# A change to a kernel

A Trainium2 kernel in Tile. Each change is traced through the code before it is run; then its result is given, and at the end why.

## The inputs

From the reference program:

~~~python
D_MODEL = 1024
BATCH = 1
SEQ = 1024
DEPTH = 2
HEAD_DIM = 64
DSW_GROUPS = ((128, 1), (512, 4), (2048, 16))
DSW_HEADS_PER_GROUP = 4
DSW_HEADS = DSW_HEADS_PER_GROUP * len(DSW_GROUPS)
SB_HEADS = D_MODEL // (4 * HEAD_DIM)
W_A = DSW_HEADS * HEAD_DIM
W_B = SB_HEADS * HEAD_DIM
OUT_A = DSW_HEADS_PER_GROUP * HEAD_DIM
OUT_B = W_B
N_IN = 3 * W_A + 3 * W_B + 2 * D_MODEL
BLOCK = 128
D_FF = 2816
CONV_WIDTH = 3
RMS_EPS = 1e-6
kernel_name = "hybrid_dilated_stickbreaking_gated_block"
_drawn_inputs = setup_inputs
def setup_inputs(seed: int = 0) -> dict:
    key = jax.random.key(seed)
    ks = jax.random.split(key, 12)
    f32 = jnp.float32
    x = jax.random.normal(ks[0], (BATCH, SEQ, D_MODEL), f32)
    norm1 = 1.0 + 0.05 * jax.random.normal(ks[1], (DEPTH, D_MODEL), f32)
    w_in = jax.random.normal(ks[2], (DEPTH, D_MODEL, N_IN), f32) * D_MODEL ** -0.5
    b_gate = 0.01 * jax.random.normal(ks[3], (DEPTH, 2 * D_MODEL), f32)
    w_br = jax.random.normal(ks[4], (DEPTH, OUT_A + OUT_B, D_MODEL), f32) * OUT_A ** -0.5
    w_o = jax.random.normal(ks[5], (DEPTH, D_MODEL, D_MODEL), f32) * D_MODEL ** -0.5
    norm2 = 1.0 + 0.05 * jax.random.normal(ks[6], (DEPTH, D_MODEL), f32)
    w_up = jax.random.normal(ks[7], (DEPTH, D_MODEL, 2 * D_FF), f32) * D_MODEL ** -0.5
    conv_w = jax.random.normal(ks[8], (DEPTH, CONV_WIDTH, D_FF), f32) * CONV_WIDTH ** -0.5
    conv_b = 0.01 * jax.random.normal(ks[9], (DEPTH, D_FF), f32)
    w_down = jax.random.normal(ks[10], (DEPTH, D_FF, D_MODEL), f32) * D_FF ** -0.5
    norm_f = 1.0 + 0.05 * jax.random.normal(ks[11], (D_MODEL,), f32)
    return {"x": x, "norm1": norm1, "w_in": w_in, "b_gate": b_gate, "w_br": w_br, "w_o": w_o,
            "norm2": norm2, "w_up": w_up, "conv_w": conv_w, "conv_b": conv_b, "w_down": w_down,
            "norm_f": norm_f}
def setup_inputs(seed=0):
    import zlib
    import numpy as np
    out = dict(_drawn_inputs(seed))
    spreads = {}
    factors = {'b_gate': 25.687, 'conv_b': 7.577}
    for name, (base, spread) in spreads.items():
        noise = np.random.default_rng([zlib.crc32(name.encode()), seed]).standard_normal(out[name].shape)
        drawn = base * np.exp(spread * noise) if base else spread * noise
        out[name] = __import__('jax').numpy.asarray(drawn.astype(out[name].dtype))
    for name, factor in factors.items():
        out[name] = (out[name] * factor).astype(out[name].dtype)
    return out
~~~

## The kernel

This version passes the check below. Parts that the changes do not touch are left out, as marked.

~~~python
from contextlib import nullcontext
import concourse.bass as bass
import concourse.tile as tile
from concourse import mybir
from concourse._compat import with_exitstack
from concourse.masks import make_identity
F32 = mybir.dt.float32
F32R = mybir.dt.float32r
I32 = mybir.dt.int32
BF16 = mybir.dt.bfloat16
AF = mybir.ActivationFunctionType
ALU = mybir.AluOpType
PSUM = bass.MemoryType.PSUM
DRAM = bass.MemoryType.DRAM
P = 128
T = 1024
D = 1024
KD = D // P
HF = 512
# ... lines 20 to 30 left out
NRAW = 2
# ... lines 32 to 40 left out
SECOND = 0.35
LOW = 66
RATE = (1.03, 1.17, 1.27, 1.32)
RATE_N = 0.75
RATE_T = 0.58
EARLY = 5
LEAD = 6
# ... lines 48 to 54 stand in the diff
FAR_JOIN = 6
TWICE = 2
def f32(ap):
    return ap.bitcast(F32)
@with_exitstack
def trunk_kernel(ctx, tc, x, norm1, w_in, b_gate, w_br, w_o, norm2, w_up, conv_w, conv_b, w_down, norm_f, out, depth=None, probe=None):
    nc = tc.nc
# ... lines 62 to 65 left out
    sb = ctx.enter_context(tc.tile_pool(name="sb", bufs=1))
    ps = ctx.enter_context(tc.tile_pool(name="ps", bufs=2, space=PSUM))
    dr = ctx.enter_context(tc.tile_pool(name="dr", bufs=1, space=DRAM))
# ... lines 69 to 80 left out
    def masks():
# ... lines 82 to 87 left out
        pool.affine_select(over[:, HF - P : HF], over[:, HF - P : HF], [[-1, P]], ALU.is_gt, 1.0, base=0, channel_multiplier=1)
# ... lines 89 to 94 left out
        LAST["base"] = dve.tensor_tensor(base2, t[1], t[0], ALU.add).ins.name
    g1 = cp.tile([P, 1, KD], F32, name="g1")
    g2 = cp.tile([P, 1, KD], F32, name="g2")
    bg = cp.tile([P, 1, 16], F32, name="bg")
    cw = cp.tile([P, 3, NF], F32, name="cw")
    cb = cp.tile([P, 1, NF], F32, name="cb")
    g0 = cp.tile([P, KD], F32, name="g0")
# ... lines 102 to 107 stand in the diff
    sk = [dr.tile([2, 2, 64, T], F32, name=f"sk{i}") for i in range(4)]
    sq = [dr.tile([2, 2, 64, T], F32, name=f"sq{i}") for i in range(4)]
    sv = [dr.tile([P, n, KD, P], F32, name=f"sv{n}") for n in (4, 2, 2)]
    dn = [dr.tile([4, T], F32, name=f"dn{i}") for i in range(2)]
    fd = dr.tile([4, T], F32, name="fd")
    def bank(tag, name):
        return ps.tile([P, 512], F32, tag=tag, name=name)
    def small(name, dtype=F32):
        return sb.tile([P, 512], dtype, tag="pt", bufs=PT, name=name)
    def big(name, dtype=F32):
        return sb.tile([P, 2, T], dtype, tag="e8", bufs=6, name=name)
    def quarter(name, dtype=F32, c=HF):
        return sb.tile([P, 2048 // c, c], dtype, tag="xa", bufs=4, name=name)
    def split(hi, lo, src, turn=None, behind=None):
        one = act.copy(hi, src)
        if behind:
            tc.add_manual_dep(one.ins, behind[0], NO_SYNC, reason="behind")
        if turn == "is":
            LAST["act"] = one.ins.name
        elif turn == "waits" and "act" in LAST:
            tc.add_manual_dep(one.ins, LAST["act"], NO_SYNC, reason="in turn")
        LAST["hi"] = one.ins.name
        two = dve.tensor_tensor(lo, src, f32(hi), ALU.subtract)
        if behind:
            tc.add_manual_dep(two.ins, behind[1], NO_SYNC, reason="behind")
        if turn == "is":
            LAST["dve"] = two.ins.name
        return two
    def weights(src, cols, place=None, eng=None):
        per = 512 // cols
        got = []
        src = src.rearrange("(k p) n -> p k n", p=P)
        for r in range(0, KD, per):
            raw = sb.tile([P, per, cols], F32, tag="wr", bufs=NRAW, name="w_raw")
            nc.sync.dma_start(raw, src[:, r : r + per, :])
            if place:
                hi, lo = (x.rearrange("p (k c) -> p k c", c=cols)[:, r : r + per, :] for x in place)
            else:
                hi = sb.tile([P, per, cols], F32R, tag="wh", bufs=4, name="w_hi")
                lo = sb.tile([P, per, cols], F32R, tag="wl", bufs=4, name="w_lo")
            if eng:
                eng.tensor_copy(hi, raw)
                LAST.setdefault("pools", []).append(pool.tensor_tensor(lo, raw, f32(hi), ALU.subtract).ins.name)
            else:
                split(hi, lo, raw)
            got += [(hi[:, i, :], lo[:, i, :]) for i in range(per)]
        return got
    def product(o, pairs, first=True, last=True, share=False):
        n = len(pairs)
        quantum = 2 * 512 // o.shape[-1]
        for i, ((lh, ll), (rh, rl)) in enumerate(pairs):
            pe.matmul(o, lh, rh, start=(first and i == 0), stop=False, skip_group_check=share)
            pe.matmul(o, lh, rl, start=False, stop=False, skip_group_check=share)
            pe.matmul(o, ll, rh, start=False, stop=(last and i == n - 1), skip_group_check=share)
            if i % quantum == quantum - 1 and i < n - 1:
                yield
    def drive(side, main, ratio, lead=0):
        due = 0.0
        for _ in range(lead):
            next(main, 0)
        for _ in side:
            due += ratio
            while due >= 1.0:
                due -= 1.0
                if next(main, 0) == 0:
                    due = -1e9
        for _ in main:
            pass
    def abreast(*gens):
        gens = list(gens)
        while gens:
            for g in list(gens):
                if next(g, 0) == 0:
# ... lines 181 to 183 left out
    def relay(*units, primed=False):
        if not primed:
            next(units[0])
        for i, u in enumerate(units):
            if i + 1 < len(units):
                next(units[i + 1])
            yield from u
    class Dense:
        def __init__(self):
            self.main, self.plain, self.seven, self.done = [], [], [], set()
            self.side, self.later, self.hooks = [], {}, []
            self.now = self.nxt = None
            self.due, self.count = 0.0, 0
            self.started = False
# ... lines 198 to 203 stand in the diff
                return [name, gen, seven, 0]
            if self.plain:
                return [None, self.plain.pop(0), False, 0]
            if self.seven and self.started:
                return [None, self.seven.pop(0), True, 0]
            return None
        def ready(self, unit, most=1):
            while most and unit[3] < (READY if unit[2] else 1):
                next(unit[1])
                unit[3] += 1
                most -= 1
        def prime(self, most):
            if self.nxt is None:
                self.nxt = self.choose()
            self.ready(self.nxt, most)
        def at(self, ahead, f):
            self.later.setdefault(self.count + ahead, []).append(f)
        def aside(self):
            if self.side and self.side[0][0] <= self.done:
                self.side.pop(0)[1]()
        def fetch(self):
            def there(i):
                return i < 16 and {"N11" if i else "N10", f"1{i // 8}", f"2{i // 8}"} <= self.done
            def there_v(i):
                return i < 16 and self.near == 4 and {"v1", "v2"} <= self.done
            def row(j):
                return j < 16 and f"K{j // 4}" in self.done and self.rows >= j - 3
            def row_v(j):
                return j < self.b and self.free[3 - j % 4] >= j // 4
            def whole(v):
                return v < 4 and self.b == 16 and self.rows == 16 and {f"K{4 + v}", f"V{4 + v}"} <= self.done and self.near >= v
# ... lines 235 to 245 left out
            while self.kq < self.scored + 2 and there(self.kq):
                fetch_kq(self.kq)
                self.at(LEAD_T if self.kq > 1 else LEAD - 2 * self.kq, lambda i=self.kq: self.done.add(f"F{i}"))
                self.kq += 1
            while self.v < self.applied + 4 and there_v(self.v):
                fetch_v(self.v)
                self.v += 1
        def share(self):
# ... lines 254 to 259 stand in the diff
            while True:
                if self.now is None:
                    self.now, self.nxt = self.nxt or self.choose(), None
                    if self.now is None:
                        return bool(self.later) and self.share()
                    self.ready(self.now, READY)
                    if self.now[2] and not self.started:
                        while self.side:
                            n = len(self.side)
                            self.aside()
                            assert len(self.side) < n, (self.side, self.done)
                        self.started = True
                        self.begin()
                if self.nxt is None:
# ... lines 274 to 276 left out
                word = next(self.now[1], 0)
# ... lines 278 to 282 left out
                elif word == "turn" or not self.now[2]:
# ... lines 284 to 305 left out
        def finish(self):
            while self.step():
                pass
# ... lines 309 to 311 left out
    def attend(dense, items):
        late = None
        for i, (name, first, rest, rate, make) in enumerate(items):
            if i == 0:
                dense.until(first)
# ... lines 317 to 325 left out
            for m, (t, p) in enumerate(micro):
                seq.append(t)
                if m == 0 and late:
                    seq.append(late)
                if m >= 1:
                    seq.append(micro[m - 1][1])
# ... lines 332 to 336 left out
            def begin():
                nonlocal pending, nxt, nmicro
# ... lines 339 to 342 left out
            if pending or i + 1 == len(items):
                seq.append(late)
# ... lines 345 to 347 left out
            for j, f in enumerate(seq):
# ... lines 349 to 364 left out
            if nxt:
                for f in nxt:
                    f()
                    if name[0] == "T":
# ... lines 369 to 373 left out
    H = [[None, None], [None, None]]
    def h_part(n, k):
        return H[n][0][:, k, :], H[n][1][:, k, :]
    def new_h(n):
        H[n] = [
            sb.tile([P, KD, HF], F32R, tag=f"hh{n}", name=f"hh{n}"),
            sb.tile([P, KD, HF], F32R, tag=f"hl{n}", name=f"hl{n}"),
        ]
    X = [None, None]
    def xc(n, e, sub=slice(0, HF)):
        return X[n][e // 4][:, e % 4, sub]
    def x_move(n, out):
        for h in range(2):
            there = xs[n][:, 4 * h : 4 * h + 4, :]
            nc.sync.dma_start(*((there, X[n][h]) if out else (X[n][h], there)))
    def x_in(n, h):
        if h == 0:
            X[n] = [None, None]
        X[n][h] = quarter(f"x{n}")
        nc.sync.dma_start(X[n][h], xs[n][:, 4 * h : 4 * h + 4, :])
    ACC = [None, None]
    def norm_add(n, e, first=False):
        if first:
            ACC[n] = sb.tile([P, HF], F32, tag="ql", bufs=2, name="nrm")
        acc = ACC[n]
        sq = acc if first else small("sq")
        act.activation(sq, xc(n, e), AF.Square)
        if not first:
            dve.tensor_tensor(acc, acc, sq, ALU.add)
    def gain_in(n, e):
        x = xc(n, e)
        act.mul(x, x, g1[:, 0, e : e + 1])
    def table(func, after):
        junk = sb.tile([P, 1], F32, tag="junk", name="junk")
        return act.activation(junk, after, func, bias=eps[:, 0:1], scale=0.0)
    S, B = {}, {}
    def kept_f32(n, e):
        i = e % 4
        if n == 0 or e < 2:
            if e % 2 == 0:
                B[n, e] = sb.tile([P, 2, HF], F32, **(dict(tag="ql", bufs=2) if n else dict(tag="p4", bufs=4)), name="b_f32")
                B[n, e], B[n, e + 1] = B[n, e][:, 0, :], B[n, e][:, 1, :]
        elif e < 7:
            B[n, e] = small("b_f32")
        else:
            B[n, e] = sb.tile([P, HF], F32, tag="bias", name="b_f32")
        return B[n, e]
    RAW = {}
    def raw_h(n):
        for k in range(2):
            x = quarter("h_raw") if n else big("h_raw").rearrange("p a (b c) -> p (a b) c", c=HF)
            RAW[n, k] = x
    def new_s(t):
        hi, lo = big("t_hi", F32R), big("t_lo", F32R)
        S[t] = [tuple(x.rearrange("p a (b c) -> p (a b) c", c=HF)[:, i, :] for x in (hi, lo)) for i in range(4)]
    def first_sum():
        new_s(3)
        for i in range(4):
            s3 = small("s3")
            dve.tensor_tensor(s3, B[0, 4 + i], B[0, i], ALU.subtract)
            split(*S[3][i], s3)
            yield
    def norm(n, gain, tag, then=None, keep=False, raw=False):
        acc = ACC[n]
        ss = sb.tile([P, 8], F32, tag="ss", bufs=2, name="ss")
        yield
        tot = bank(tag, "nrm_t")
        for c in range(4):
            pe.matmul(tot[:, c : c + 1], acc[:, c * P : (c + 1) * P], ones, start=True, stop=True, skip_group_check=True)
        yield
        act.activation(ss[:, 0:4], tot[:, 0:4], AF.Sqrt, bias=eps[:, 0:1], scale=1.0 / D)
# ... lines 445 to 448 left out
        rb = bank(tag, "nrm_b")
# ... lines 450 to 453 left out
        if raw:
            raw_h(n)
        for e in range(KD):
            hf = kept_f32(n, e) if keep else RAW[n, e // 4][:, e % 4, :] if raw else small("hf")
            with tc.high_priority(offset=AHEAD) if keep and n else nullcontext():
                dve.scalar_tensor_tensor(hf, xc(n, e), gain[:, e : e + 1], rb, ALU.mult, ALU.mult)
                hi, lo = H[n][0][:, e, :], H[n][1][:, e, :]
                act.copy(hi, hf)
                LAST["h"] = dve.tensor_tensor(lo, hf, f32(hi), ALU.subtract).ins.name
            if e < KD - 1:
                yield
    R = {}
    def new_v(name):
        return [sb.tile([P, 4, 4, P], F32R, tag="ql", bufs=2, name=name) for _ in range(2)]
    def values_part(vt, w, ms):
        for m in ms:
            o = bank("ps", "v_ps")
            for j in range(2):
                t = 2 * m + j
                n, c = t // 4, t % 4
                tok = slice(c * P, (c + 1) * P)
                pairs = []
                for k in range(KD):
                    hh, hl = h_part(n, k)
                    pairs.append(((hh[:, tok], hl[:, tok]), w[k]))
                yield from product(o[:, j * 256 : (j + 1) * 256], pairs)
# ... lines 480 to 490 left out
    def keep_kq(c, n, u, hi, lo):
        there = (sq if c else sk)[u // 2][:, :, :, n * HF : (n + 1) * HF]
        for x, src in enumerate((hi, lo)):
# ... lines 494 to 502 left out
    def kq_half(c, w, n):
        o = bank("ps", "kq_ps"[c:])
        yield from product(o, [(w[k], h_part(n, k)) for k in range(KD)])
        hi, lo = small("kq_h", F32R), small("kq_l", F32R)
# ... lines 507 to 510 left out
    def head(l, dense=None):
# ... lines 512 to 538 left out
        pe.matmul(o, ql, k, start=False, stop=True, skip_group_check=True)
    def parts(src, n, name):
        hi, lo = small(name + "h", F32R), small(name + "l", F32R)
        with tc.high_priority(offset=AHEAD):
# ... lines 543 to 546 left out
        for i, (vals, to, at) in enumerate(todo):
            pe.matmul(o[:, to], vals, part_[0][:, at], start=(first and i == 0), stop=False, skip_group_check=True)
        for i, (vals, to, at) in reversed(list(enumerate(todo))):
# ... lines 550 to 553 left out
        with tc.high_priority(offset=AHEAD):
            act.copy(tmp[0:64, :n], o[64:128, :])
            dve.tensor_tensor(dst, o[0:64, :], tmp[0:64, :n], ALU.add)
    SCANS = []
# ... lines 558 to 561 left out
            R["slots"] = sb.tile([P, 4, 2, 256], F32R, tag="xa", bufs=4, name="slots")
# ... lines 563 to 582 left out
    def stick_item(dense, u, qp):
        q, k, v = R["slots"][:, qp], R["kv"][:, 0, :], R["kv"][:, 1, :]
        pr, s = divmod(u, 2)
        rows, st, shared, left = {}, {}, {}, []
        def score(a):
            L = P * (2 * qp + a + 1)
# ... lines 589 to 610 left out
        def scans(most):
            while SCANS and most:
                most -= 1
                _, bt, sv, c0, c1, L = SCANS.pop(0)
# ... lines 615 to 633 left out
        def apply(kb):
            first = kb == 2 * qp
# ... lines 636 to 652 left out
    def near_item(dense, pr, s):
# ... lines 654 to 656 left out
            R["on"] = sb.tile([P, 2, T], F32, tag="xa", bufs=4, name="on")
        slot = 2 * pr + s
        q, kv, on, st = R["slots"], R["kvn", slot], R["on"], R["st0", pr]
        k, v = kv[:, 0, :], kv[:, 1, :]
        got, shared = {}, {}
        def score(m):
            if m == 0:
                shared["bias"] = sb.tile([P, 512], F32, tag="bias", name="bias0")
                dve.tensor_scalar(shared["bias"][:, 0:256], base0, SLOPES[slot], None, ALU.mult)
# ... lines 666 to 678 left out
                dve.tensor_tensor_reduce(pp, zz, shared["bias"][:, c:256], 1.0, 3e38, ALU.add, ALU.min, nm)
# ... lines 680 to 682 left out
        def turn(i, some):
            tp = bank("t", "t0")
            w = 0
            for kb, bs in some:
                for b in bs:
                    col = 256 * (b % 4) + (P if b == kb else 0)
# ... lines 689 to 727 left out
    def fetch_kq(i):
# ... lines 729 to 731 left out
        t, there = R["kq", i % 2], tk[i // 8][i // 4 % 2, :, i % 4]
        with tc.high_priority(offset=AHEAD):
# ... lines 734 to 739 left out
    def far_item(dense, pr, s, r, share):
        i = 8 * pr + 4 * s + r
        slot = 2 * pr + s
# ... lines 743 to 747 left out
        def score():
            if r == 0:
                bias = share["bias"] = sb.tile([P, 2, 256], F32, tag="bias", name="bias1")
                dve.tensor_scalar(bias[:, 0, :], base0, 4.0 * SLOPES[4 + slot], None, ALU.mult)
                dve.tensor_scalar(bias[:, 1, :], base2, 4.0 * SLOPES[8 + slot], None, ALU.mult)
            bias = share["bias"]
# ... lines 754 to 782 left out
        def apply(g):
# ... lines 784 to 790 left out
            if r % 2 == 1 and g == 1:
                if R["ot", pr] is None:
                    R["ot", pr] = sb.tile([P, T], F32, tag="ot", name="ot")
# ... lines 794 to 843 left out
    def join(dense, pr):
        on, ot = R["on"], R["ot", pr]
        def sent(step):
            first, second = R["fx", pr]
            for n in range(2):
# ... lines 849 to 851 left out
                if step == 0:
                    one = dve.tensor_tensor(second[:, half], second[:, half], ot[:, half], ALU.mult)
                elif step == 1:
                    one = dve.tensor_tensor(mine, mine, first[:, half].rearrange("p (r j) -> p r j", r=4), ALU.mult)
                else:
                    one = dve.tensor_tensor(mine, mine, far, ALU.add)
# ... lines 858 to 864 left out
        other = ot.rearrange("p (r n j) -> p n r j", r=4, n=2)
# ... lines 866 to 880 left out
    def yields(one):
        for k in ("red", "dve"):
            if k in LAST:
                tc.add_manual_dep(one.ins, LAST[k], NO_SYNC, reason="in turn")
    def piece(src, turn=None, behind=None):
        hi = sb.tile([P, 512], F32R, tag="wh", bufs=4, name="w_hi")
        lo = sb.tile([P, 512], F32R, tag="wl", bufs=4, name="w_lo")
# ... lines 888 to 897 left out
    def block_sums(dense, l):
        b12, b22, b11, b21 = (lambda i, n=n, k=k: RAW[n, k][:, i, :] for n in range(2) for k in range(2))
        room = {}
# ... lines 901 to 907 left out
        def sum1(i):
            one = dve.tensor_tensor(free(1, i), b12(i), b11(i), ALU.subtract)
# ... lines 910 to 916 left out
        def in_two(t, i):
# ... lines 918 to 922 left out
            src = room[t, i] if t in (1, 3) else (b11 if t == 2 else b21)(i)
            split(*S[t][i], src, "waits", LAST["head"])
# ... lines 925 to 976 left out
    def pair(dense, l, offs, tiled, put):
# ... lines 978 to 981 left out
        raw = sb.tile([P, 4, 512], F32, tag="ql", bufs=2, name="in_a")
# ... lines 983 to 988 left out
        a11, a12, a21, a22 = (raw[:, i, :] for i in range(4))
# ... lines 990 to 997 left out
        w5 = piece(a21, "waits", [LAST["pair"]] * 2)
# ... lines 999 to 1002 left out
        for dst, src in ((a21, a22), (a11, a12)):
            one = after(dve.tensor_tensor(dst, src, a11, ALU.subtract))
# ... lines 1005 to 1008 left out
        w3 = piece(a11, "waits")
        u = sb.tile([P, T], F32, tag="wr", bufs=NRAW, name="u")
# ... lines 1011 to 1015 left out
        with tc.high_priority(offset=AHEAD):
            act.copy(view(u1), grid(pa))
        w7 = piece(a21, "waits")
        yield from seven(pc, w5, S[1], True, True)
        yield
        with tc.high_priority(offset=AHEAD):
# ... lines 1022 to 1024 left out
        with tc.high_priority(offset=AHEAD):
# ... lines 1026 to 1031 left out
        with tc.high_priority(offset=AHEAD):
            LAST["pair"] = dve.tensor_tensor(view(u2), view(u2), grid(pc), ALU.add).ins.name
        put(0, 0, u2, a11)
        yield
        yield "turn"
        yield from seven(pa, w7, S[3], False, True)
        with tc.high_priority(offset=AHEAD):
            LAST["pair"] = dve.tensor_tensor(view(u5), view(u5), grid(pa), ALU.add).ins.name
        put(1, 0, u5, a21)
# ... lines 1041 to 1043 left out
        pb = bank("ps", "i_b")
        yield from seven(pb, w2, half(1, 1), True, True)
        with tc.high_priority(offset=AHEAD):
            LAST["pair"] = dve.tensor_tensor(view(u1), view(u1), grid(pb), ALU.add).ins.name
        put(0, 1, u1, a12)
# ... lines 1049 to 1053 left out
        last = small("last")
        with tc.high_priority(offset=AHEAD):
            act.copy(view(last), grid(pa))
        put(1, 1, last)
        yield
    def pair_kq(dense, l, g, pr):
        off = 256 * g + P * pr
        def put(c, n, x, room=None):
            if (c, n) == (1, 1):
                dense.at(2, lambda: store(c, n, x, room))
            else:
                store(c, n, x, room)
        def store(c, n, x, room):
            hi = room.bitcast(F32R) if room is not None else small("kq_h", F32R)
            hv, lv, xv = (t.rearrange("p (r j) -> p r j", r=4) for t in (hi, x.bitcast(F32R), x))
            names = in_parts(c, -SCALE, hv, lv, xv)
            if (c, n) == (1, 1) and "act" in LAST:
                for one, there in zip(names, (LAST["act"], LAST["dve"])):
                    tc.add_manual_dep(one, there, NO_SYNC, reason="in turn")
            for src, kind in ((hv, 1 + c), (lv, 3 * c)):
                there = tk[pr][:, :, :, g - 1, kind, n * P : (n + 1) * P]
                nc.sync.dma_start(there.rearrange("s p r j -> (s p) r j"), f32(src))
# ... lines 1076 to 1078 left out
    def pair_near(dense, l, u):
        offs = (OFF_KA + 64 * u - 256, OFF_QA + 64 * u - 256) if u > 3 else (OFF_KB + 64 * u, OFF_QB + 64 * u)
        def put(c, n, x, room=None):
            hi = room.bitcast(F32R) if room is not None else small("kq_h", F32R)
            lo = x.bitcast(F32R)
            in_parts(c, -SCALE if u > 3 else SCALE, hi, lo, x)
            keep_kq(c, n, u, hi, lo)
# ... lines 1086 to 1088 left out
    def pair_v(dense, l, g):
        def turn(c, n, f):
            tp = bank("o", "v_t")
# ... lines 1092 to 1094 left out
            vv = sb.tile([P, 2, 4, P], F32R, tag="ot", name="vv")
            wv = vv.rearrange("p h r c -> p r h c")
            with tc.high_priority(offset=AHEAD):
                act.copy(wv[:, :, :, 0:64], tw)
                dve.tensor_tensor(wv[:, :, :, 64:128], tw, f32(wv[:, :, :, 0:64]), ALU.subtract)
            if g:
                there = tv[c][:, :, :, g - 1, n * P : (n + 1) * P].rearrange("h r p c -> p (h r) c")
                nc.sync.dma_start(there, f32(vv).rearrange("p h r c -> p (h r) c"))
            else:
                nc.sync.dma_start(sv[1 + c][:, :, 4 * n : 4 * n + 4, :], f32(vv))
            if (c, n) == (1, 1):
                dense.done |= {f"v{g}"} if g else {f"V{u}" for u in range(4, 8)}
        def put(c, n, x, room=None):
            dense.at(4 + c + 2 * n, lambda: turn(c, n, x))
        off = OFF_VA + 256 * g
        return pair(dense, l, (off, off + P), g > 0, put)
    def pair_gate(dense, l, e):
# ... lines 1112 to 1125 stand in the diff
        dense = Dense()
        gates = [pair_gate(dense, l, e) for e in range(KD)]
        dense.seven = gates[EARLY:]
        dense.main = [
            *((None, set(), f, True) for f in (pair_near(dense, l, 2), *gates[:EARLY], pair_v(dense, l, 0), pair_near(dense, l, 4), pair_near(dense, l, 6))),
            *((None, set(), f, True) for f in (pair_v(dense, l, 1), pair_kq(dense, l, 1, 0), pair_kq(dense, l, 2, 0))),
# ... lines 1132 to 1137 stand in the diff
            units = relay(heads.pop(l)[0], primed=True)
            for i, _ in enumerate(pending):
                for _ in range(HEAD if i == 0 else i % 3 > 0):
                    next(units, None)
            dense.prime(1)
            for _ in units:
                dense.aside()
        else:
            first_units = relay(head(l, dense))
            with tc.manual_schedule(engines={ET.Activation, ET.DVE}):
                next(pending)
                next(first_units)
                for n in (1, 2):
                    next(pending)
                    for _ in range(n):
                        next(first_units)
            for i, _ in enumerate(pending):
                for _ in range(2):
                    next(first_units, None)
                if i == 3:
                    dense.prime(1)
            next(vectors)
            for _ in first_units:
                dense.aside()
        dense.done.add("head")
        for _ in vectors:
            pass
        items = []
        for j in range(16):
            items.append((f"B{j}", [f"FB{j // 4 * 4 + 3}"], [], RATE[3 - j % 4], lambda j=j: stick_item(dense, j // 4, 3 - j % 4)))
        for v in range(4):
            items.append((f"N{v // 2}{v % 2}", [f"FN{v}"], [], RATE_N, lambda v=v: near_item(dense, v // 2, v % 2)))
        for pr in range(2):
            share = {}
            for i in range(8):
                if i % 4 == 0:
                    share = {}
# ... lines 1175 to 1180 stand in the diff
            nc.sync.dma_start(ob, obd)
            R["ob"] = ob
        def in_two(nm, halves=range(2)):
            src = R["ob" if nm == "b" else "on"]
            if nm not in oh:
                oh[nm] = big("oh_" + nm, F32R), big("ol_" + nm, F32R)
            hi, lo = oh[nm]
            for n in halves:
                for c in range(2):
                    sl = slice(n * HF, (n + 1) * HF)
                    one = split(hi[:, c, sl], lo[:, c, sl], src[:, c, sl])
                    if nm == "b" and n:
                        yields(one)
        branches()
        todo = [(n, e0 + i) for e0 in range(0, KD, 2) for n in range(2) for i in range(2)]
        gts, wbs, late = {}, [], []
        def gate_load(i):
            if i < len(todo):
                n, e = todo[i]
                gt = gts[i] = sb.tile([P, 2, HF], F32, tag="p4", bufs=4, name="gin")
                nc.sync.dma_start(gt, gs[e, n])
        def gate_on(i):
            if i < len(todo):
                n, e = todo[i]
                for ab in range(2):
                    one = act.activation(gts[i][:, ab, :], gts[i][:, ab, :], AF.Sigmoid, bias=bg[:, 0, ab * KD + e : ab * KD + e + 1])
                    if i == 0:
                        tc.add_manual_dep(one.ins, LAST["act"], NO_SYNC, reason="behind")
        def gate_in(i):
            gate_load(i)
            gate_on(i)
# ... lines 1212 to 1227 stand in the diff
        dense.hooks = [lambda: in_two("b", [0]), lambda: branch_in(0)]
        dense.finish()
        in_two("b", [1])
        in_two("a")
        gate_on(1)
        gate_on(2)
        order = [(i, ab) for ab in (1, 0) for i in range(AHEAD_B)]
        order += [(i, ab) for i in range(AHEAD_B, len(todo)) for ab in range(2)]
        seen = {}
        for i, ab in order:
            n, e = todo[i]
            sl = slice(n * HF, (n + 1) * HF)
            if i not in seen:
                if e == 0:
# ... lines 1242 to 1250 stand in the diff
            (wh, wl), (xh, xl) = wb[ab], oh["ab"[ab]]
            for _ in product(o, [((wh[:, c, ec], wl[:, c, ec]), (xh[:, c, sl], xl[:, c, sl])) for c in range(2)]):
                pass
            with tc.high_priority(offset=AHEAD):
                dve.tensor_tensor(gt[:, ab, :], gt[:, ab, :], o, ALU.mult)
# ... lines 1256 to 1262 stand in the diff
                merged(*late.pop(0))
# ... lines 1264 to 1278 stand in the diff
        def at(ahead, f):
            due.setdefault(now[0] + ahead, []).append(f)
        def new_c(j):
            if j == 1:
                C[j] = [small("cv"), small("cv")]
                return None
            c = sb.tile([P, 2, HF], F32, **(dict(tag="p4", bufs=4) if j % 2 else dict(tag="ot")), name="cv")
# ... lines 1286 to 1289 left out
        def conv(j, u):
            tap, bias = taps(j)
            c = new_c(j)
            act.activation(c, u, AF.Identity, bias=bias, scale=tap[2])
            yield
            dve.scalar_tensor_tensor(c[:, 1:], u[:, 0 : T - 1], tap[1], c[:, 1:], ALU.mult, ALU.add)
            dve.scalar_tensor_tensor(c[:, 2:], u[:, 0 : T - 2], tap[0], c[:, 2:], ALU.mult, ALU.add)
# ... lines 1297 to 1299 left out
        def conv_half(j, n, o, halo):
            tap, bias = taps(j)
# ... lines 1302 to 1304 left out
            act.activation(c, o, AF.Identity, bias=bias, scale=tap[2])
            dve.scalar_tensor_tensor(c[:, 1:], o[:, 0 : HF - 1], tap[1], c[:, 1:], ALU.mult, ALU.add)
            dve.scalar_tensor_tensor(c[:, 2:], o[:, 0 : HF - 2], tap[0], c[:, 2:], ALU.mult, ALU.add)
            if n == 0:
                dve.tensor_copy(halo, o[:, HF - 2 : HF])
# ... lines 1310 to 1313 left out
        def gated(j, n, v):
# ... lines 1315 to 1317 left out
            def less(dst, a, b):
                return lambda: dve.tensor_tensor(dst, a, b, ALU.subtract)
            if j % 2 == 0:
                c11, c12 = C[j]
                if n == 0:
                    at(3, lambda: spill(j, 0, c11))
                else:
                    at(4, less(c11, c12, c11))
                    at(6, lambda: spill(j, 5, c11))
            elif n == 1:
                s1, c12 = C[j - 1]
                c21 = C[j][0]
                at(1, less(c12, c, c12))
                at(1, less(s1, c, s1))
                at(later[0], lambda: spill(j, 6, c))
                at(later[1], lambda: spill(j, 2, c12))
                at(later[1], less(c, c21, s1))
                at(later[2], lambda: spill(j, 1, s1))
                at(later[3], lambda: spill(j, 4, c21))
                at(later[4], lambda: spill(j, 3, c))
        def spill(j, i, src):
            g = sb.tile([P, 2, HF], F32R, tag="p4", bufs=4, name="g")
            split(g[:, 0, :], g[:, 1, :], src)
            nc.sync.dma_start(gd[j // 2, i], f32(g))
        def chain(units):
            for _ in range(READY):
                next(units[0])
            for i, u in enumerate(units):
                now[1] = i
                then = units[i + 1] if i + 1 < len(units) else iter(())
                next(then, None)
                for word in u:
                    if word == "turn":
                        next(then, None)
# ... lines 1352 to 1360 left out
        def part(j, vv, n, w, halo):
            o = bank("s" if vv else "ps", "u_ps")
            yield from product(o, [(w[k], h_part(n, k)) for k in range(KD)])
            with tc.high_priority(offset=AHEAD):
                if vv == 0:
                    conv_half(j, n, o, halo)
                else:
                    gated(j, n, o)
            yield
# ... lines 1370 to 1391 left out
        def sums():
# ... lines 1393 to 1404 left out
        def up(j):
            def src(vv):
                return w_up[l][:, vv * DFF + j * P : vv * DFF + (j + 1) * P].rearrange("(k p) n -> p k n", p=P)
            raw = sb.tile([P, 4, 512], F32, tag="ql", bufs=2, name="up_a")
            for vv in range(2):
                nc.sync.dma_start(raw[:, 2 * vv : 2 * vv + 2, :].rearrange("p a (k n) -> p (a k) n", n=P), src(vv))
            a11, a12, a21, a22 = (raw[:, i, :] for i in range(4))
# ... lines 1412 to 1425 left out
            u = sb.tile([P, T], F32, tag="wr", bufs=NRAW, name="u")
# ... lines 1427 to 1472 left out
        def down(box):
            flat = [(g, k) for g in range(len(GROUPS)) for k in range(7)]
            count = len(flat)
            into = ((0, 0), (1, 0), (1, 1), (0, 1), (0, 0), (1, 1), (1, 0))
            at = [sum(GROUPS[:g]) for g in range(len(GROUPS))]
            raws, ws, gp, temps, banks = {}, {}, {}, {}, {}
# ... lines 1479 to 1481 left out
                t = sb.tile([P, 2, T], F32, tag="ql", bufs=2, name="wd_raw") if tag == "ql" else big("wd_raw")
# ... lines 1483 to 1501 left out
            def prep_one(s, v, i):
                g, k = flat[v]
                a11, a12, a21, a22 = raws[g, i]
                if k == 0:
                    temps[i] = small("wd_s")
                    dve.tensor_tensor(temps[i], a11, a21, ALU.subtract)
                    src = a11
                elif k == 1:
                    dve.tensor_tensor(a21, a21, a22, ALU.add)
                    dve.tensor_tensor(a11, a21, a11, ALU.subtract)
                    src = a11
                elif k == 6:
                    dve.tensor_tensor(a11, a12, a11, ALU.subtract)
                    src = a11
                else:
                    src = {2: temps[i], 3: a22, 4: a12, 5: a21}[k]
# ... lines 1518 to 1525 left out
            def prep(s, most=3):
                while state["w"] < min(s + most, count):
# ... lines 1528 to 1531 left out
                    room = 4 - used.count("w") + (4 - used.count("p4") if g else 0)
# ... lines 1533 to 1572 left out
            for s, (g, k) in enumerate(flat):
# ... lines 1574 to 1586 left out
                main, other = ("t", "o"), ("ps", "s")
                if g % 2:
                    main, other = other, main
# ... lines 1590 to 1621 left out
        for _ in steps:
# ... lines 1623 to 1639 left out
    def leave(rest, last):
        ss = sb.tile([P, 8], F32, tag="ss", bufs=2, name="ss")
        fs = sb.tile([P, 8], F32, tag="ss", bufs=2, name="fs")
        add = sb.tile([P, 6, 16], F32, tag="sw", bufs=1, name="add")[:, 0, :]
# ... lines 1644 to 1659 left out
        def first_half():
            act.activation(ss[:, 0:4], totals(0), AF.Sqrt, bias=eps[:, 0:1], scale=1.0 / D)
            dve.reciprocal(fs[:, 0:4], ss[:, 0:4])
            yield
            for c in range(4):
                for d2 in range(2):
                    yield
                    tp = turned(0, c, d2)
                    y, there = place(0, c, d2)
                    if (c + d2) % 2:
                        dve.tensor_scalar(y, tp, fs[:, c : c + 1], None, ALU.mult)
                    else:
                        act.mul(y, tp, fs[:, c : c + 1])
                    nc.sync.dma_start(there, y)
# ... lines 1674 to 1678 left out
        def tokens(c):
# ... lines 1680 to 1683 left out
            ws, gp = last()
# ... lines 1685 to 1700 left out
            y, there = place(1, c, 0)
# ... lines 1702 to 1705 left out
            y, there = place(1, c, 1)
# ... lines 1707 to 1717 left out
    def first():
        g_raw = sb.tile([KD, P], F32, tag="ot", name="g_raw")
# ... lines 1720 to 1723 left out
        xr, rest, tps, parts, factor, raw_t, part = {}, {}, {}, {}, {}, {}, {}
        raw = big("w_raw").rearrange("p a (b c) -> p (a b) c", c=256)
        wv = early["wv"] = []
        def load(i):
            if i < 8:
                xr[i] = sb.tile([P, T], F32, tag="p4", bufs=4, name="xr")
                nc.sync.dma_start(xr[i], xin[i * P : (i + 1) * P, :])
        def weights_in(r):
            nc.sync.dma_start(raw[:, r : r + 2, :], w_in[0].rearrange("(k p) n -> p k n", p=P)[:, r : r + 2, OFF_VB : OFF_VB + 256])
        def weights_hi(r):
            hi = sb.tile([P, 2, 256], F32R, tag="wh", bufs=4, name="w_hi")
            lo = sb.tile([P, 2, 256], F32R, tag="wl", bufs=4, name="w_lo")
# ... lines 1736 to 1738 left out
        def weights_lo(r, eng=dve):
            hi, lo = parts[r]
            one = eng.tensor_tensor(lo, raw[:, r : r + 2, :], f32(hi), ALU.subtract)
# ... lines 1742 to 1800 left out
        def again(k):
            t = slice(0, TWICE * P)
            for e in range(4 * k, 4 * k + 4):
                hi, lo = (f32(y[:, e, t]) for y in H[0])
                one = pool.tensor_tensor(RAW[0, k][:, e - 4 * k, t], hi, lo, ALU.add)
# ... lines 1806 to 1864 left out
    def setup(l):
        todo = [(g2, norm2[l : l + 1]), (bg, b_gate[l : l + 1]), (cw, conv_w[l]), (cb, conv_b[l : l + 1])]
        todo.append((g1, norm1[l + 1 : l + 2] if l + 1 < depth else norm_f.rearrange("(a d) -> a d", a=1)))
        raw = sb.tile([P, 2, HF], F32, tag="ot", name="raw_c").rearrange("p a (b c) -> p (a b) c", c=P)
        rows = []
        for i, (dst, src) in enumerate(todo):
# ... lines 1871 to 1874 left out
        at = [sum(rows[:i]) for i in range(len(rows) + 1)]
        for i, n in enumerate(rows):
            pe.transpose(pt[:, at[i] : at[i + 1]], raw[:n, i, :], ident[:n, :n])
        for i, (dst, src) in enumerate(todo):
# ... lines 1879 to 1886 left out
def kernel(**inputs):
# ... lines 1888 to 1892 left out
    for name in _INS:
        a = np.ascontiguousarray(inputs[name])
        arrays[f"in_{name}_dram"] = a
        args.append(nc.dram_tensor(f"in_{name}_dram", a.shape, mybir.dt.from_np(a.dtype), kind="ExternalInput").ap())
    args.append(nc.dram_tensor("out_0_dram", (1, T, D), F32, kind="ExternalOutput").ap())
# ... lines 1898 to 1901 left out
~~~

## The check

Each version is built for the chip and then run in the instruction-level simulator with its race detector on. The run must end, and the outputs must be finite and agree with the reference within bounds. A version can fail by a data race, a semaphore race, a deadlock, NaN or inf, wrong values, a read of memory that it has not written, or a refusal by the build. The simulator fills memory that was never written with NaN and refuses most reads of bytes that still belong to an earlier tile. Tile gives a tile its slot at its first write; tiles of one tag take their slots in the order in which the code first writes them, while other ready work may be reordered; a deadlock over slots is found when the kernel is built. The race detector takes semaphore waits and drains, with what follows from them, as order. Queue order serves between TensorE's matmuls and transposes, except in the row-tile case below; on another engine it does not order a compute instruction's write after an earlier compute instruction's read, whatever the distance. It also counts as data races, when nothing orders them, two engines on one PSUM bank and 32-partition quadrant, reads included; two matmuls from different row tiles of one tiling mode into one bank and quadrant; and two Pool instructions in which different Q7 cores both read or both write the same 16 partitions, the cores being counted from each operand's start partition. A wait on an engine's compute instruction covers its earlier compute instructions. Most reads of SBUF or PSUM bytes last written under another tensor's name are refused, padding included.

## Change 1, to the kernel above

~~~diff
--- before.py
+++ after.py
@@ -48,7 +48,7 @@
 LEAD_N = 7
 LEAD_T = 3
 AHEAD_B = 3
-X_AT = (3, 5, 14, 15)
+PREP = 14
 AHEAD = 200
 JOIN = 4
 SEND = 4
@@ -102,6 +102,8 @@
     xs = [dr.tile([P, KD, HF], F32, name=f"xs{n}") for n in range(2)]
     gs = dr.tile([KD, 2, P, 2, HF], F32, name="gs")
     gd = dr.tile([NF // 2, 7, P, 2, HF], F32, name="gd")
+    wod = dr.tile([7, 4, P, 2, 512], F32, name="wod")
+    brd = dr.tile([4, P, 2, T], F32, name="brd")
     obd = dr.tile([P, 2, T], F32, name="obd")
     tk = [dr.tile([2, 64, 4, 2, 4, 256], F32, name=f"tk{i}") for i in range(2)]
     tv = [dr.tile([2, 4, P, 2, 256], F32, name=f"tv{i}") for i in range(2)]
@@ -198,6 +200,7 @@
             self.scored = self.applied = self.kq = self.v = 0
             self.rows, self.near, self.free = 0, 0, [0] * 4
             self.b = self.n = self.bv = 0
+            self.prep = None
         def choose(self):
             if self.main and self.main[0][1] <= self.done and not (self.plain and self.main[0][3]):
                 name, _, gen, seven = self.main.pop(0)
@@ -254,6 +257,8 @@
             self.count += 1
             for f in self.later.pop(self.count, ()):
                 f()
+            if self.prep and self.count > PREP:
+                if next(self.prep, 7) == 7: print("prepdone", self.count, self.rows, self.near); self.prep = iter(())
             self.fetch()
             return True
         def step(self):
@@ -1112,14 +1117,124 @@
         def put(c, n, x, room=None):
             nc.sync.dma_start(gs[e, n, :, c, :], x)
         return pair(dense, l, (OFF_G + e * P, OFF_G + D + e * P), False, put)
-    def wo_chunk(l, n, e):
-        w = weights(w_o[l][:, e * P : (e + 1) * P], P)
-        yield
-        o = bank("ps", "o_ps")
-        yield from product(o, [(w[k], h_part(n, k)) for k in range(KD)])
-        dve.tensor_tensor(xc(n, e), xc(n, e), o, ALU.add)
-        norm_add(n, e, e == 0)
-        yield
+    def prepare(l):
+        many = 0
+        def out(src, there):
+            nonlocal many
+            t = small("w_two", F32R) if many % 2 else sb.tile([P, 512], F32R, tag="bias", name="w_two")
+            many += 1
+            act.copy(t[:, 0:256], src)
+            yields(dve.tensor_tensor(t[:, 256:512], src, f32(t[:, 0:256]), ALU.subtract))
+            nc.sync.dma_start(there, f32(t).rearrange("p (h n) -> p h n", h=2))
+        def into(dst, a, b, op):
+            yields(dve.tensor_tensor(dst, a, b, op))
+        def load(src):
+            raw = sb.tile([P, 4, 256], F32, tag="ot", name="w_one")
+            nc.sync.dma_start(raw, src)
+            return [raw[:, i, :] for i in range(4)]
+        for e2 in range(4):
+            blocks = load(w_br[l].rearrange("(k p) n -> p k n", p=P)[:, :, 256 * e2 : 256 * e2 + 256])
+            for _ in range(3):
+                yield
+            for k, x in enumerate(blocks):
+                out(x, brd[e2][:, :, 256 * k : 256 * k + 256])
+                yield
+        for i in range(4):
+            for c in range(2):
+                raw = sb.tile([P, 2, 2, 256], F32, tag="ot", name="w_one")
+                for j in range(2):
+                    src = w_o[l][(2 * i + j) * P : (2 * i + j + 1) * P, :].rearrange("p (f n) -> p f n", f=2)
+                    nc.sync.dma_start(raw[:, j], src[:, :, 256 * c : 256 * c + 256])
+                a11, a21, a12, a22 = (raw[:, j, f, :] for j in range(2) for f in range(2))
+                for _ in range(3):
+                    yield
+                col = slice(256 * c, 256 * c + 256)
+                for k, x in ((0, a11), (3, a22), (4, a12)):
+                    out(x, wod[k, i][:, :, col])
+                    yield
+                for k, dst, x, y, op in (
+                    (2, a11, a11, a21, ALU.subtract),
+                    (5, a21, a21, a22, ALU.add),
+                    (1, a22, a22, a11, ALU.subtract),
+                    (6, a12, a12, a22, ALU.subtract),
+                ):
+                    into(dst, x, y, op)
+                    out(dst, wod[k, i][:, :, col])
+                    yield
+    def out_proj(keep):
+        order = (0, 4, 1, 2, 3, 5, 6)
+        into = ((0, 0), (1, 0), (1, 1), (0, 1), (0, 0), (1, 1), (1, 0))
+        ws, sums, banks = {}, {}, {}
+        def load(at):
+            if at >= len(order):
+                return
+            k = order[at]
+            ws[k] = []
+            for i in range(4):
+                if at % 2 == 0:
+                    if i % 2 == 0:
+                        t = sb.tile([P, 2, 2, 512], F32R, tag="ql", bufs=2, name="wo_in")
+                    nc.sync.dma_start(f32(t[:, i % 2]), wod[k, i])
+                    ws[k].append((t[:, i % 2, 0, :], t[:, i % 2, 1, :]))
+                else:
+                    w = [sb.tile([P, 512], F32R, tag=tag, bufs=4, name="wo_in") for tag in ("wh", "wl")]
+                    for h in range(2):
+                        nc.sync.dma_start(f32(w[h]), wod[k, i][:, h, :])
+                    ws[k].append(w)
+        def new_sum(k):
+            hi, lo = big("m_hi", F32R), big("m_lo", F32R)
+            sums[k] = [tuple(x.rearrange("p a (b c) -> p (a b) c", c=HF)[:, i, :] for x in (hi, lo)) for i in range(4)]
+        def part(k, i):
+            if k in sums:
+                return sums[k][i]
+            return h_part(int(k > 4), 2 * i + int(k in (4, 6)))
+        def beside(k, e):
+            c11, c12, c21 = keep[0, 0], keep[1, 0], keep[0, 1]
+            if k == 0:
+                dve.tensor_tensor(c11[:, e, :], c12[:, e, :], c11[:, e, :], ALU.add)
+                if e == 0:
+                    new_sum(1)
+                split(*sums[1][e], c11[:, e, :])
+            elif k == 4:
+                dve.tensor_tensor(c21[:, e, :], c21[:, e, :], c11[:, e, :], ALU.subtract)
+                if e == 0:
+                    new_sum(2)
+                split(*sums[2][e], c12[:, e, :])
+                if e == 3:
+                    x_in(1, 0)
+            elif k == 1:
+                if e == 0:
+                    new_sum(3)
+                split(*sums[3][e], c21[:, e, :])
+                if e == 3:
+                    x_in(1, 1)
+                    x_in(0, 1)
+        load(0)
+        load(1)
+        yield
+        for at, k in enumerate(order):
+            if k == 0:
+                banks[0] = banks[1] = banks[2] = banks[3] = [bank("to"[e // 2], "o_ps") for e in range(4)]
+            elif k in (4, 5):
+                banks[k] = banks[6] = [bank(("ps", "s")[e // 2], "o_ps") for e in range(4)]
+            for e in range(4):
+                o, c = banks[k][e], slice(e * P, (e + 1) * P)
+                for i in range(4):
+                    (wh, wl), (gh, gl) = ws[k][i], part(k, i)
+                    pe.matmul(o, wh[:, c], gh, start=(i == 0 and k in (0, 4, 5)), stop=False, skip_group_check=True)
+                    pe.matmul(o, wh[:, c], gl, start=False, stop=False, skip_group_check=True)
+                    pe.matmul(o, wl[:, c], gh, start=False, stop=(i == 3), skip_group_check=True)
+                    if i == 1:
+                        yield
+                n, f = into[k]
+                x = xc(n, 4 * f + e)
+                with tc.high_priority(offset=AHEAD):
+                    dve.tensor_tensor(x, x, o, ALU.add)
+                beside(k, e)
+                if k > 2:
+                    norm_add(n, 4 * f + e, e == 0 and k in (4, 5))
+                yield
+            load(at + 2)
     def mixer(l, pending):
         R.clear()
         vectors = setup(l)
@@ -1132,6 +1247,7 @@
             *((None, set(), f, True) for f in (pair_v(dense, l, 2), pair_kq(dense, l, 1, 1), pair_kq(dense, l, 2, 1))),
         ]
         dense.side, dense.begin = block_sums(dense, l)
+        dense.prep = prepare(l)
         dense.done |= {"K0", "K1", "V0", "V1", "V2", "V3"} | ({"wv"} if l else set())
         if l:
             next(vectors)
@@ -1175,6 +1291,8 @@
                 items.append((f"T{pr}{i}", [f"F{8 * pr + i}"], [], RATE_T, lambda pr=pr, i=i, share=share: far_item(dense, pr, i // 4, i % 4, share)))
         dense.fetch()
         attend(dense, items)
+        for _ in dense.prep:
+            pass
         oh = {}
         def branches():
             ob = sb.tile([P, 2, T], F32, tag="xa", bufs=4, name="ob_in")
@@ -1212,16 +1330,26 @@
         def branch_in(i):
             if i < len(todo):
                 e, wb = todo[i][1], big("br_w", F32R)
-                raw = sb.tile([P, 4, 256], F32, tag="wr", bufs=NRAW, name="br_raw")
-                nc.sync.dma_start(raw, w_br[l].rearrange("(k p) n -> p k n", p=P)[:, :, e * P : (e + 2) * P])
+                nc.sync.dma_start(f32(wb), brd[e // 2])
                 parts_ = [[wb[:, h, 512 * q : 512 * q + 512].rearrange("p (k n) -> p k n", k=2) for h in range(2)] for q in range(2)]
-                for q in (1, 0):
-                    split(*parts_[q], raw[:, 2 * q : 2 * q + 2, :])
                 wbs.append(parts_)
+        keep = {}
+        def merge(n, e):
+            if e < 2 and (n, e) != (1, 1):
+                keep[n, e] = quarter("m_part")
+            return small("mrg") if n and e % 2 else keep[n, e % 2][:, e // 2, :]
         def merged(n, e, m):
-            act.copy(H[n][0][:, e, :], m)
-            pool.tensor_tensor(H[n][1][:, e, :], m, f32(H[n][0][:, e, :]), ALU.subtract)
-        wo = [wo_chunk(l, n, e) for n in range(2) for e in range(KD)]
+            hi, lo = H[n][0][:, e, :], H[n][1][:, e, :]
+            if n and e % 2 == 0:
+                t = small("mrg")
+                dve.tensor_tensor(t, m, keep[0, 0][:, e // 2, :], ALU.subtract)
+                split(hi, lo, t)
+                return
+            act.copy(hi, m)
+            pool.tensor_tensor(lo, m, f32(hi), ALU.subtract)
+            if n:
+                other = keep[1, 0][:, e // 2, :]
+                dve.tensor_tensor(other, m, other, ALU.subtract)
         for i in range(3):
             gate_load(i)
         gate_on(0)
@@ -1242,9 +1370,8 @@
                     new_h(n)
                 if i % 4 == 0:
                     wb = wbs.pop(0)
-                if i in X_AT:
-                    late_x = X_AT.index(i)
-                    x_in(late_x // 2, late_x % 2)
+                if i == 6:
+                    x_in(0, 0)
             gt = gts[i]
             ec = slice((e % 2) * P, (e % 2 + 1) * P)
             o = bank("s" if ab and i < 2 else (("ps", "s"), ("t", "o"))[ab][i // 2 % 2], "br_ps")
@@ -1256,7 +1383,7 @@
             seen[i] = seen.get(i, 0) + 1
             if seen[i] == 1:
                 continue
-            m = small("mrg")
+            m = merge(n, e)
             dve.tensor_tensor(m, gt[:, 0, :], gt[:, 1, :], ALU.add)
             late.append((n, e, m))
             if len(late) > 1:
@@ -1264,15 +1391,21 @@
             gate_in(i + 3)
             if i % 4 == 1:
                 branch_in(i + 3)
-            if i == 12:
-                next(wo[0])
+            if i == 9:
+                wo = out_proj(keep)
+                next(wo)
         merged(*late.pop(0))
         table(AF.Sqrt, gt[:, 1, 0:1])
         S.clear()
         def first_half():
             yield from norm(0, g2[:, 0, :], "t", keep=True)
             yield from first_sum()
-        drive(first_half(), relay(*wo, primed=True), 2.5, 36)
+        side = first_half()
+        for n in (42, 0, 0, 2, 1):
+            for _ in range(n):
+                next(wo)
+            next(side)
+        drive(side, wo, 1.0)
         return norm(1, g2[:, 0, :], "t", AF.Gelu, True)
     def ffn(l, pending, final):
         C, due, now = {}, {}, [0, 0]
~~~

### Trace

1. The diff, hunk by hunk.
- `X_AT` is replaced by `PREP = 14`.
- New DRAM tiles: `wod` [7,4,P,2,512] and `brd` [4,P,2,T].
- `Dense.prep`; `share` advances it by one yield per count after 14, and prints at its end.
- `wo_chunk` is removed. `prepare` uses tags `ot`, `bias` and `pt` and writes `brd` and `wod`. `out_proj` uses tags `ql`, `wh`, `wl`, `e8` and PSUM tags `t`, `o`, `ps`, `s`.
- `mixer` sets `dense.prep` and drains it after `attend`.
- `branch_in` loads `brd`; `merge` and `merged` keep three `xa` tiles.
- `x_in` moves: (0,0) at i == 6, the others inside `out_proj`.
- `wo` starts at i == 9; the driving of `first_half` changes.

2. Weight algebra. `a11, a21, a12, a22 = (raw[:, j, f, :] ...)` runs j outside and f inside, so a11 = (j0,f0), a21 = (j0,f1), a12 = (j1,f0), a22 = (j1,f1). Blocks 0, 3 and 4 go out before any change. Then a11 = a11-a21 (k 2), a21 = a21+a22 (k 5), a22 = a22-(a11-a21) = a21+a22-a11 (k 1), a12 = a12 minus that (k 6). These are the left sums of a seven-product scheme. Is a raw operand overwritten too early? a22 changes only after k 5 has used it, and a21 is not used raw again. Consistent.

3. Activation algebra. Write b11, b21 for even and odd chunks of H[0], and b12, b22 for H[1]. `merged` writes H[1] even = b12-b11, H[1] odd = b22, and `other` = b22-b12 in `keep[1,0]`. In `beside`, k 0 makes c11 = b22-b12+b11 and splits it into `sums[1]`. k 4 makes c21 = b21-c11 and `sums[2]` = b22-b12. k 1 splits c21 into `sums[3]`.

4. Products. `part` takes k 0: b11, 4: b21, 1: T2, 2: T3, 3: -T4, 5: T1 (H[1] even), 6: b22. The shared bank for 0..3 holds P1, then P1+P6 into (1,0), then +P7 into (1,1), then -P4 into (0,1). k 4 adds P2 to (0,0), k 5 adds P5 to (1,1), and k 6, in the same bank as k 5, adds P5+P3 to (1,0). All four blocks are the right sums. `start` is set for k 0, 4 and 5 at i == 0 only. Each e has its own bank, so no `first_mm` clears another group's bits; the Trainium skill's PSUM page says the clear covers a bank, and each group has one alone.

5. Layouts. `out` writes hi to `t[:, 0:256]` and lo to the rest, sent as `p (h n)` into `brd[e2][:, :, 256k:...]`. `branch_in` reads `wb[:, h, 512q:512q+512]` as two k of 256 columns, and e // 2 picks 256*e2 = e*128. For `wod`, c = 0, 1 fills columns 0..511 of each of 7 x 4 blocks before `load` reads whole [P,512] halves. `for _ in dense.prep` finishes every block before `branches`, so every byte is written under that name before its read, and the drain works for an exhausted `iter(())` too. Sizes are 4 KiB in `ot`, 8 KiB in `ql`, 2 KiB in `wh`, `wl` and `bias`, as earlier users have.

6. `xa`, 4 slots. Keep tiles come at (0,0), (0,1), (1,0), then X[0][0] at i == 6; the earlier `on` and `ob` are last read by `in_two`. k 0 adds into X[0][0], as does k 4. After k 4 e == 3, keep[0,0] and keep[1,0] have had their last reads, so `x_in(1, 0)` finds room; k 1 needs exactly that. After k 1, c21 is dead, and X[1][1] and X[0][1] fit for k 2 and k 3. `x_in` with h == 1 does not reset X. Closed.

7. `e8`, 6 slots: oh and ol for a and b are four, `br_w` two. `sums[1]` is first written in k 0, after all branch products, then `sums[2]` and `sums[3]` make six. `S[3]` waits for k 1 to release `sums[1]`, which needs nothing later. Closed.

8. `ql`, 2 slots, the tight one. Order of first writes: k 0 takes A, B; `load(2)` takes C, D for k 1; `norm_add` at k 4 e == 0 asks for ACC[0]; `load(4)` takes E, F for k 3; `load(6)` takes G, H; then ACC[1]. Does this lock? C and D follow k 0. ACC[0] waits for k 1's matmuls. These need `sums[1]`, X[1][0] only for the later add, and their banks, none of which needs ACC[0]. The k 4 squares of e = 1..3 wait in `pt`; no k 1 matmul reads `pt`.

9. Then ACC[0] holds one slot until norm(0), which needs k 3. E has the other, and F waits for E. Within e == 0, the i = 2, 3 matmuls need F, while e = 1..3 with i = 0, 1 need E. Is that a cycle? The four e are in four different banks, so e = 1..3's i = 0, 1 matmuls do not depend on F. They are ready work and may be issued first; E is then released, F is loaded, and k 3 ends. It is slow but not circular.

10. G takes F's slot, and H takes ACC[0]'s after the `tot` matmuls. Those need bank tag `t`, which k 3's add for e == 0 frees. By 42 calls of `wo`, 40 finish k 0, 4, 1, 2 and 3, so all norm_adds of n = 0 exist in the code before `next(side)` reads `ACC[0]`. ACC[1] then waits for k 6's matmuls, which do not read it. Closed, subject to the scheduler's reordering.

11. `wh`, `wl`: four each for k 4, then k 2, then k 5; each load follows the product two places earlier. Closed.

12. `prepare` in `bias` and `ot`, each with one slot. `bias0` is held through a near item, and `w_two` interleaves; it only waits for release. Trouble would need `w_one` to wait behind `R["ot", pr]`, which lives to `join`, while a later `bias1` queues behind a `w_two` fed from it. That requires `prepare` still to run in the far items. Its length is 4*7 + 8*10 = 108 yields, one per count from 15. The number of counts before the first far `ot` lies partly in omitted lines of `step` and `attend`. A `vv` queuing behind `w_one` waits only for a few further yields, before the 7-count lead of a near item in ordinary cases. The printed lines do not show a cycle.

13. Engines. `prepare` uses ACT, DVE and DMA on SBUF; `yields` adds only edges to earlier instructions. Pool in `merged` touches SBUF alone. H[0] rewritten by norm(0) follows k 0 and k 4 reads, and H[1] follows k 5 and k 6, by tracked dependencies. In `drive`, the rest of `wo` is exhausted before `norm(1)`. The `print` has no effect on the instructions.

14. Weighed: algebra, layout and slots of `xa` and `e8` close. The riskiest access is F in `ql`, closed by `banks[0] = ... [bank("to"[e // 2], "o_ps") for e in range(4)]`, which keeps the e chains independent. The remaining doubt is a slot deadlock there or in `ot`/`bias`. The forecast is a pass.

Verdict before the run: it passes the check (chance of passing: 64 in 100).

### Result

The version deadlocked.

~~~text
DeadlockException: Deadlock detected!
Tile w_raw_7309 (needed by I-7310, InstDMACopy from kernel.py::144) is waiting for a slot of tag 'wr' of pool 'sb' (bufs=2); all of that tag's slots are held by w_raw_7297, w_raw_7303.
Tile wo_in_6964 (needed by I-6965, InstDMACopy from kernel.py::1177) is waiting for a slot of tag 'ql' of pool 'sb' (bufs=2); all of that tag's slots are held by nrm_6818, wo_in_6961.
Tile w_hi_7299 (needed by I-7301, InstTensorCopy from kernel.py::124) is waiting for a slot of tag 'wh' of pool 'sb' (bufs=4); all of that tag's slots are held by wo_in_7019, wo_in_7023, wo_in_7027, wo_in_7031.
If the tiles on a line above must be live at the same time, raise bufs= for their tag or give some of them another tag.
  line 2031, in kernel: with tile.TileContext(nc) as tc:
~~~

## Trying a fix

The second line holds the ring. `load(4)` wants two `ql` tiles for k 3: `wo_in_6961` got one, and `wo_in_6964` waits, because `nrm_6818`, the `ACC[0]` made at k 4 with e == 0, has the other until `norm(0)`, which needs all of k 3. Step 9 let the later e run first. The `wh` tiles of k 5, 7019 to 7031, show that k 5's matmuls stay behind too, so PE likely keeps the code's order: e = 0 with i = 2 needs 6964, while 6961 is read up to e = 3. The `wh` and `wr` lines only queue behind. `out_proj` set it off by pairing weights beside `norm_add`. The sum needs room outside `ql`. Tag `bias` is free between the drained `prepare` and `kept_f32(1, 7)` at printed places; `ACC[1]`, the same slip behind k 6's pair, goes there too.

~~~diff
--- before.py
+++ after.py
@@ -398,7 +398,7 @@
         nc.sync.dma_start(X[n][h], xs[n][:, 4 * h : 4 * h + 4, :])
     ACC = [None, None]
-    def norm_add(n, e, first=False):
+    def norm_add(n, e, first=False, **room):
         if first:
-            ACC[n] = sb.tile([P, HF], F32, tag="ql", bufs=2, name="nrm")
+            ACC[n] = sb.tile([P, HF], F32, **(room or dict(tag="ql", bufs=2)), name="nrm")
         acc = ACC[n]
         sq = acc if first else small("sq")
@@ -1233,5 +1233,5 @@
                 beside(k, e)
                 if k > 2:
-                    norm_add(n, 4 * f + e, e == 0 and k in (4, 5))
+                    norm_add(n, 4 * f + e, e == 0 and k in (4, 5), tag="bias")
                 yield
             load(at + 2)
~~~

Both `ql` slots now serve the k 3 pair, then the k 6 pair. `ACC[1]` waits in the one `bias` slot for the `tot` matmuls of `norm(0)`, which need only squares of n = 0 and come right after k 5's e == 0. Both tiles take 2 KiB, as `bias` already does, so space does not grow. The risks are a left-out `bias` user before `norm(1)` and a later fault that this deadlock hid. A pass is likelier than not. Chance of passing: 77 in 100.

The patched version passed the check.

The run confirms that the sums in `bias` leave `ql` free of the deadlock; it did not test the `ACC[1]` move alone, and the patched version was not run on a chip. The patch cures the fault for the check. "the same slip" is false: `load(6)` stands in the code before k 5's e == 0, so with `ACC[0]` out of `ql` the k 6 pair gets both slots first, and an `ACC[1]` in `ql` would wait without holding one of them.

## Why change 1 failed

The deciding rule comes from the code and the build: two `ql` slots cannot serve one product's two weight tiles beside a sum that lives until after that product. Separate PSUM banks remove a data dependence but do not promise that later matmuls pass a stalled one. In the earlier kernel `wo_chunk` took its weights from `wh` and `wl`, so `nrm` had no such rival in `ql`.

On a chip. The build stops while the instructions are being ordered, so no program exists and nothing reaches a chip.

The trace in hindsight. Step 9 went wrong. It found the exact holders, then closed with "They are ready work and may be issued first". That ready work may be reordered does not promise that it will be, so no release of E could rest on it. With PE keeping the code's order, as it likely does, counting printed tiles was enough: two for k = 3 plus one `nrm` alive until `norm(0)`, against `bufs=2`.

Step 14 rested on the same claim and quoted the `banks[0] = ...` line, which separates banks but orders no matmul. Step 10's `ql` order inherits it. Its count of 40 calls for five products is right, 2 yields per e and 8 per product. Step 12's doubt about `ot` and `bias` did not appear in the message; the patched version keeps that use of both tags and passed with the sums added to `bias`.

To carry over. When a change loads a product's operands under a tag that also holds a long-lived accumulator, count the tiles that the product needs live together, and the accumulator with them, against `bufs`. Do not let a slot's release depend on the scheduler moving later matmuls ahead of a stalled one.
